# A change to a kernel

A Trainium2 kernel in raw Bass. Each change is traced through the code before it is run; then its result is given, and at the end why.

## The inputs

From the reference program:

~~~python
D_MODEL = 1024
BATCH = 1
SEQ = 256
DEPTH = 2
POOL_WINDOWS = (2, 4, 8, 16)
N_POOL_GROUPS = len(POOL_WINDOWS)
POOL_WIDTH = D_MODEL // 2
POOL_GROUP = POOL_WIDTH // N_POOL_GROUPS
RET_HEADS = 4
RET_QK_DIM = 64
RET_V_DIM = 128
RET_WIDTH = RET_HEADS * RET_V_DIM
RET_CHUNK = 128
ROPE_BASE = 10000.0
AB_SPLITS = (POOL_WIDTH,
             POOL_WIDTH + RET_HEADS * RET_QK_DIM,
             POOL_WIDTH + 2 * RET_HEADS * RET_QK_DIM,
             POOL_WIDTH + 2 * RET_HEADS * RET_QK_DIM + RET_WIDTH)
AB_IN = POOL_WIDTH + 2 * RET_HEADS * RET_QK_DIM + 2 * RET_WIDTH
AB_OUT_IN = POOL_WIDTH + RET_WIDTH
HGRN_HEADS = 8
HGRN_EXPAND = 128
HGRN_FDIM = HGRN_HEADS * HGRN_EXPAND
HGRN_V_DIM = D_MODEL // HGRN_HEADS
HGRN_CHUNK = 32
C_SPLITS = (HGRN_FDIM, 2 * HGRN_FDIM, 2 * HGRN_FDIM + D_MODEL)
C_IN = 2 * HGRN_FDIM + 2 * D_MODEL
PEER_HEADS = 8
PEER_NKEYS = 128
PEER_EXPERTS = PEER_NKEYS * PEER_NKEYS
PEER_KEY_DIM = 256
PEER_HALF = PEER_KEY_DIM // 2
def setup_inputs(seed=0):
    out = dict(first_inputs(seed))
    for name, value in second_inputs(seed + 1).items():
        if name != "x":
            out[name + "_2"] = value
    return out
def setup_inputs(seed=0):
    import zlib
    import numpy as np
    out = dict(_drawn_inputs(seed))
    spreads = {}
    factors = {'pool_scale': 3.306, 'ret_norm_g': 3.698, 'hgrn_norm_g': 4.118}
    for name, (base, spread) in spreads.items():
        noise = np.random.default_rng([zlib.crc32(name.encode()), seed]).standard_normal(out[name].shape)
        drawn = base * np.exp(spread * noise) if base else spread * noise
        out[name] = jnp.asarray(drawn.astype(out[name].dtype))
    for name, factor in factors.items():
        out[name] = (out[name] * factor).astype(out[name].dtype)
    return out
~~~

## The kernel

This version passes the check below. Parts that the changes do not touch are left out, as marked.

~~~python
from contextlib import ExitStack
import numpy as np
import concourse.bass as bass
from concourse import mybir
F32 = mybir.dt.float32
F32R = mybir.dt.float32r
BF16 = mybir.dt.bfloat16
FP16 = mybir.dt.float16
U32 = mybir.dt.uint32
ALU = mybir.AluOpType
ACT = mybir.ActivationFunctionType
AX = mybir.AxisListType.X
P = 128
D = 1024
DC = D // P
T = 256
NT = T // P
# ... lines 18 to 23 left out
KEYS = 128
# ... lines 25 to 43 left out
SG, SR, SP_ = 4, 6, 64
SH = SG * SR
SW = SH * SP_
DN_ALPHA = 4.0 ** 0.25
# ... lines 48 to 61 left out
class Slab:
    def __init__(self, base, turn=None):
        self.base, self.turn = base, turn
    def __add__(self, n):
        return Slab(self.base + n, self.turn)
    def __sub__(self, n):
        return Slab(self.base - n, self.turn)
    @property
    def slot(self):
        return self.base % SLOTS
    def index(self, less=0):
        n = self.base - less
        return n if self.turn is None else self.turn * SLOTS + n
    def half(self):
        return self.base // 2 if self.turn is None else self.turn // 2 * SLOTS + self.base // 2
    def round(self, times=1, more=0):
        n = (self.base // SLOTS) * times + more
        return n if self.turn is None else self.turn * times + n
class Steps:
    def __init__(self, eng, sem):
        self.eng, self.sem, self.n = eng, sem, 0
    def do(self, ins):
        ins.then_inc(self.sem, 1)
        self.n += 1
    def join(self):
        self.eng.wait_ge(self.sem, self.n)
class Kernel:
    def __init__(self, nc, ctx, dram, out, stages):
# ... lines 90 to 92 left out
        self.count = {}
        for name, n, kind in STREAM:
            if STAGE_OF[name] not in stages:
                continue
            self.count[name] = n
# ... lines 98 to 105 left out
        def ps(name, shape):
            return ctx.enter_context(nc.psum_tensor(name, shape, F32))
        self.sem_names = []
        def sem(name):
            self.sem_names.append(name)
            return ctx.enter_context(nc.semaphore(name))
# ... lines 112 to 117 left out
        self.big = sb("work", [P, KEYS * T])
# ... lines 119 to 121 left out
        self.oh1 = self.oh1_all[:, :, :, :]
        self.pairs = sb("pairs_of_i1_i2", [P, 2, T, 2], FP16)
        self.i1, self.i2 = self.pairs[:, 0, :, :], self.pairs[:, 1, :, :]
        self.oh2_all = sb("gated_onehot_i2", [P, 2, PARTS, GB, EARLY], FP16)
        self.oh2 = self.oh2_all[:, :, :, :, :]
        self.mask2 = sb("mask_i2", [P, GB, EARLY], FP16)
        self.gate_all = sb("pairs_of_gate", [P, 3 * T * 2], FP16)
        self.gate = self.gate_all[:, 0:PARTS * T * 2].rearrange("p (b n t two) -> p b n t two", b=BATCHES, n=PARTS, t=GB)
        self.rest = self.oh2.rearrange("p j n t i -> p (j n t i)")[:, 0:2 * T].bitcast(F32)
        self.neg_i1 = sb("neg_i1", [P, T])
        self.ident = sb("ident", [P, P])
        self.iota_b = sb("iota_fp16", [P, P], FP16)
# ... lines 134 to 140 stand in the diff
        self.used = sem("slab_used")
        self.evac = sem("column_evacuated")
        self.const = sem("ident_loaded")
        self.iota = sem("iota_loaded")
        self.xload = sem("x_loaded")
        self.param = [sem(f"norm_param{i}_loaded") for i in range(3)]
        self.dve_step = sem("dve_step")
        self.act_step = sem("act_step")
# ... lines 149 to 155 stand in the diff
        self.rms_in = sem("rms_input_ready")
        self.meta_ready = sem("meta_normed")
        self.var = sem("variance_ready")
        self.sq = sem("squares_ready")
        self.std = sem("std_ready")
        self.stored = sem("output_stored")
        self.keys = sem("keys_loaded")
        self.meta = sem("meta_loaded")
        self.s_full = sem("scores_full")
        self.s_evac = sem("scores_evacuated")
        self.m_ready = sem("gate_max_subtracted")
# ... lines 167 to 187 left out
    def cols(self, s):
# ... lines 189 to 195 left out
    def rows(self, s, more=0):
# ... lines 197 to 205 left out
    def gate_pass(self, layer, late):
        if late:
            return self.col, EARLY, self.gates_before(layer, 1)
        return self.acc, 0, self.gates_before(layer, 0)
class Waits:
    def __init__(self, eng):
        self.eng, self.seen = eng, {}
    def next(self, sem, n=1):
        self.skip(sem, n)
        self.eng.wait_ge(sem, self.seen[sem.name])
    def skip(self, sem, n):
        self.seen[sem.name] = self.seen.get(sem.name, 0) + n
    def count(self, sem):
        return self.seen.get(sem.name, 0)
G_AT = (0, 2 * D, 4 * D)
NORMED = 6 * D
JUNK = 9 * D
# ... lines 223 to 230 left out
def view(t, at, *shape, p=P):
    n = int(np.prod(shape))
    v = t[0:p, at:at + n]
    if len(shape) == 1:
        return v
    names = "abcd"[:len(shape)]
    sizes = dict(zip(names[1:], shape[1:], strict=True))
    return v.rearrange(f"p ({' '.join(names)}) -> p {' '.join(names)}", **sizes)
class Lay:
    def __init__(self, k, at, end=KEYS * T):
        self.k, self.at, self.end = k, at, end
    def __call__(self, *shape, p=P):
        v = view(self.k.big, self.at, *shape, p=p)
        self.at += int(np.prod(shape))
        assert self.at <= self.end, (self.at, self.end)
# ... lines 246 to 249 left out
def sync_program(k, sp):
    w = Waits(sp)
    def put(name, s, n):
        if s.turn is not None or s.base >= SLOTS:
            sp.wait_ge(k.lo[s.slot], s.round())
        src = k.d[name][:, n, :] if name[0] == "v" else k.d[name][n, :, :]
        sp.dma_start(k.ring[s.slot][:, :], src).then_inc(k.load[s.slot], 16)
    def stream(name, at=0, to=None):
        first = k.first[name]
        to = k.count[name] if to is None else to
# ... lines 260 to 267 left out
    def row(name, dst, i, sem):
        src = k.d[name][i:i + 1, :]
        sp.dma_start(dst, src.to_broadcast([P, src.shape[1]])).then_inc(sem, 16)
    def load(dst, name, i):
        sp.dma_start(dst, k.d[name]).then_inc(k.mload[i], 16)
    def params(stage, between=lambda: None):
        def one_row(src, dst, sem):
            row(*src[:1], dst, src[1], sem)
# ... lines 276 to 279 left out
        def norm(slot, gain, bias=None):
            one_row(gain, view(k.big, G_AT[slot], D), k.param[slot])
            if bias:
                one_row(bias, view(k.big, G_AT[slot] + D, D), k.param[slot])
        if stage == "ab":
            ab = MixAB(k)
            for dst, name in ((ab.cos, "cos"), (ab.sin, "sin"), (ab.count, "pool_count"), (ab.pool_w, "pool_w"),
                              (ab.pool_scale, "pool_scale"), (ab.decay, "ret_decay")):
                one(dst, name, 0)
            one_row(("ret_g", 0), ab.gain, k.mload[0])
# ... lines 290 to 292 left out
        elif stage == "c":
# ... lines 294 to 298 left out
            one(c.gain, "hgrn_g", 1)
# ... lines 300 to 313 left out
    def peer(n):
# ... lines 315 to 317 left out
        if n:
            sp.wait_ge(k.h_part, k.parts_before(f"peer{layer}"))
        keys = view(k.big, KEYT, HP, KEYS)
        for quad in range(4):
            cut = slice(quad * 4, quad * 4 + 4)
# ... lines 323 to 340 left out
    sp.dma_start(view(k.big, JUNK, P), k.d["iota"]).then_inc(k.iota, 16)
# ... lines 342 to 345 left out
    def slab_between():
        nonlocal opened, calls
        calls += 1
        if calls >= 3 and opened < k.count[head]:
# ... lines 350 to 359 left out
    for t in range(NT):
        src = view(k.big, NORMED + t * D, D) if k.stages[-1] in ("s", "peer2") else k.h[:, t, :]
        for half in range(2):
            cut = slice(half * 512, (half + 1) * 512)
            sp.wait_ge(k.h_part, 4 * len(k.stages) - 3 + 2 * t + half)
            sp.dma_start(k.out[t * P:(t + 1) * P, cut], src[:, cut]).then_inc(k.stored, 16)
# ... lines 366 to 370 left out
def gpsimd_program(k, pool):
# ... lines 372 to 378 left out
    def stage(name, count):
        run(name, 0, count // SLOTS)
        some(name, count - count % SLOTS, count)
# ... lines 382 to 386 left out
    for name in k.stages:
        if name[:4] == "peer":
            peer(int(name[4]))
        else:
            for part in PARTS_OF[name]:
# ... lines 392 to 394 left out
                if k.first[part]:
                    stage(part, k.count[part])
                else:
                    some(part, 1, k.count[part])
class Tensor:
# ... lines 400 to 408 left out
    def bank_free(self, s):
        k = self.k
        if s.base >= SLOTS and k.cols_before[s.base - SLOTS + 1]:
            self.pe.wait_ge(k.evac, k.cols(s - (SLOTS - 1)))
    def features(self, s, n=T, fresh=False, at=0, bank=None):
        k = self.k
        bank = k.col[s.slot] if bank is None else bank
# ... lines 416 to 423 left out
        ins.then_inc(k.used, 1)
    def wide(self, s, c, banks, at=0):
        k = self.k
        self.slab_ready(s)
        for t in range(NT):
            cut = slice(at + t * P, at + (t + 1) * P)
            for half in range(2):
                n = slice(half * 512, (half + 1) * 512)
                ins = self.split_matmuls(banks[t * 2 + half][:, :], (k.x_hi[:, c, cut], k.x_lo[:, c, cut]),
                                         (k.w_hi[s.slot][:, n], k.w_lo[s.slot][:, n]), c == 0, c == DC - 1)
        ins.then_inc(k.used, 1)
    def rows(self, s, y_hi, y_lo, start, stop):
        k = self.k
        self.slab_ready(s)
        for t in range(NT):
            for half in range(2):
                cut, n = slice(t * P, (t + 1) * P), slice(half * 512, (half + 1) * 512)
                ins = self.split_matmuls(k.acc[t * 2 + half][:, :], (y_hi[:, cut], y_lo[:, cut]),
                                         (k.w_hi[s.slot][:, n], k.w_lo[s.slot][:, n]), start, stop,
                                         skip_group_check=True)
        ins.then_inc(k.used, 1)
# ... lines 445 to 449 left out
    def transpose_x(self, src, meta, parts, busy):
# ... lines 451 to 457 left out
        for t in range(NT):
            self.keep_busy(busy[t])
            for half in range(2):
                if parts:
                    pe.wait_ge(k.h_part, parts - 4 + 2 * t + half + 1)
                for c in range(4):
                    ins = pe.transpose(k.acc[t * 2 + half][:, c * P:(c + 1) * P],
                                       src[t][:, (4 * half + c) * P:(4 * half + c + 1) * P], k.ident[:, :])
                ins.then_inc(k.xt, 1)
        self.keep_busy(busy[NT])
    def peer(self, layer):
        k, pe, w = self.k, self.pe, self.w
        first = k.first[f"wq{layer}"]
        q = view(k.big, QT, HP, T)
        keys = view(k.big, KEYT, HP, KEYS)
        def scores(quad):
            w.next(k.keys, 16)
            pe.wait_ge(k.evac, k.cols_before[first + 4 * quad + 4])
            for t in range(NT):
                if quad >= 2:
                    w.next(k.s_evac)
                for j in range(4):
                    hp = quad * 4 + j
                    ins = pe.matmul(k.acc[(2 * quad + t) % 4][:, j * KEYS:(j + 1) * KEYS], q[:, hp, t * P:(t + 1) * P],
# ... lines 482 to 499 left out
        for t in range(NT):
            pe.transpose(k.misc[:, t * P:(t + 1) * P], r.i1[t], k.ident[:, :])
            pe.transpose(k.acc[0][:, t * P:(t + 1) * P], r.gate[t], k.ident[:, :])
            ins = pe.transpose(k.acc[0][:, T + t * P:T + (t + 1) * P], r.i2[t], k.ident[:, :])
# ... lines 504 to 506 left out
        def gates(b, late, wait=True):
# ... lines 508 to 551 left out
        self.row_slab(Slab(values), start=True)
# ... lines 553 to 564 left out
    def row_tail(self, end):
        k, pe = self.k, self.pe
        last = end - 1
        self.row_slab(Slab(end - SLOTS))
        def part(n, t, half):
            slot = n % SLOTS
            cut, cols = slice(t * P, (t + 1) * P), slice(half * 512, (half + 1) * 512)
            return self.split_matmuls(k.acc[t * 2 + half][:, :], (k.c_hi[slot][:, cut], k.c_lo[slot][:, cut]),
                                      (k.w_hi[slot][:, cols], k.w_lo[slot][:, cols]), False, n == last,
                                      skip_group_check=True)
        for n in (last - 1, last):
# ... lines 576 to 579 left out
        ins.then_inc(k.tile_full, 1)
        for half in range(2):
            part(last - 1, 1, half).then_inc(*((k.used, 1) if half else (k.half_done, 1)))
            part(last, 1, half).then_inc(*((k.used, 1) if half else (k.tile_full, 1)))
    def row_stage(self, name, count, at=0, to=None):
        for n in range(at, count - SLOTS if to is None else to):
            self.row_slab(Slab(self.k.first[name] + n), n == 0)
        if to is None:
            self.row_tail(self.k.first[name] + count)
def tensor_program(k, pe):
# ... lines 590 to 592 left out
    for name in k.stages:
        if name == "s" or k.after_s(name):
            src = [view(k.big, NORMED + t * D, D) for t in range(NT)]
        else:
            src = [k.h[:, t, :] for t in range(NT)]
        meta = view(k.big, NORMED + 2 * D, D, p=META) if name == "s" else None
        e.transpose_x(src, meta, k.parts_before(name), BUSY[name])
# ... lines 600 to 605 left out
class Scalar:
# ... lines 607 to 609 left out
        self.own = Steps(act, k.act_step)
    def split_lead(self, s):
        k, act = self.k, self.act
        if s.turn is None and s.base >= k.total:
            return
        if s.turn is not None or s.base >= SLOTS:
            act.wait_ge(k.used, s.index(SLOTS - 1))
        act.wait_ge(k.load[s.slot], s.round(16, 16))
        act.activation(k.w_hi[s.slot][:, :], k.ring[s.slot][:, :], ACT.Copy).then_inc(k.hi[s.slot], 1)
    def column(self, s, dst, func=ACT.Copy, n=T, src=None):
        k, act = self.k, self.act
        act.wait_ge(k.used, s.index(-1))
        src = k.col[s.slot][:, 0:n] if src is None else src(k.col[s.slot])
        act.activation(dst, src, func).then_inc(k.evac, 1)
        self.split_lead(s + self.AHEAD)
    def leads(self, first, count):
        for n in range(count):
            self.split_lead(Slab(first + n + self.AHEAD))
    def wide(self, last, parts, sem):
        k, act = self.k, self.act
        act.wait_ge(k.used, last + 1)
        for bank, dst, func in parts:
# ... lines 632 to 635 left out
        self.act.activation(k.x_hi[:, :, 0:META], k.misc[:, 0:DC * META].rearrange("p (c t) -> p c t", c=DC),
                            ACT.Copy).then_inc(k.xhi, 1)
    def lead_x(self, tiles, at=0):
        k, act, w = self.k, self.act, self.w
        for t in tiles:
            for half in range(2):
                w.next(k.xt)
                act.activation(k.x_hi[:, 4 * half:4 * half + 4, at + t * P:at + (t + 1) * P],
                               k.acc[t * 2 + half][:, :].rearrange("p (c t) -> p c t", c=4), ACT.Copy)\
                   .then_inc(k.xhi, 1)
    def std(self, src, dst, bias=0.0):
# ... lines 647 to 665 stand in the diff
        for half in range(2):
            self.w.next(k.rms_in)
            self.square(k.h[:, t, half * 512:(half + 1) * 512], 2 * t + half)
        self.tile_std(t)
    def finish(self, name, end):
        k, act = self.k, self.act
        after = k.stages[k.stages.index(name) + 1:][:1]
        act.activation(k.small[:, 46:47], k.small[:, 47:48], ACT.Sqrt)
        if after == ("s",):
            self.w.next(k.meta, 16)
            self.square(MixS(k).meta, 2 * NT)
            self.tile_std(NT)
        self.split_lead(Slab(end))
        if name in RMS_AFTER:
            for t in range(NT):
                self.tile_squares(t)
            if after:
                self.lead_x([0])
                self.split_lead(Slab(end + 1))
# ... lines 685 to 707 stand in the diff
            self.lead_x(range(NT), at=META)
    def peer(self, layer):
        k, act, w = self.k, self.act, self.w
        first = k.first[f"wq{layer}"]
        q = view(k.big, QT, HP, T)
        scores = view(k.big, SCORES, NT, HP * KEYS)
        def evacuate(quad):
            for t in range(NT):
                w.next(k.s_full)
                act.activation(scores[:, t, quad * 512:(quad + 1) * 512], k.acc[(2 * quad + t) % 4][:, :], ACT.Copy)\
                   .then_inc(k.s_evac, 1)
# ... lines 719 to 723 left out
        act_of = view(k.big, 0, KEYS, T)
# ... lines 725 to 740 left out
        act.activation(k.neg_i1[:, :], k.misc[:, 0:T], ACT.Copy, scale=-1.0).then_inc(k.i1_ready, 1)
# ... lines 742 to 750 left out
        def coef_lead(s):
            act.wait_ge(k.used, s.index(SLOTS - 1))
# ... lines 753 to 758 left out
        def onehots(b):
            act.wait_ge(k.g_full, b.index() + (k.gates_before(layer, 1) - 1))
            for t in range(GB):
                at = bass.ds(b.index() * GB + t, 1)
                act.activation(k.oh1[:, 1, t, :], k.iota_b[:, :], ACT.Abs, bias=k.neg_i1[:, at])\
                   .then_inc(k.oh1_abs, 1)
            act.wait_ge(k.oh1_abs, b.half() * GB + (k.scalar_onehots(layer) + 1) * GB)
            act.activation(k.oh1[:, 1, :, :], k.oh1[:, 1, :, :], ACT.Relu, bias=1.0, scale=-1.0)\
               .then_inc(k.oh1_ready, 1)
        def late(n, i=None):
            s = Slab(values + n + self.AHEAD, i)
            self.split_lead(s)
# ... lines 771 to 786 left out
        self.split_lead(Slab(at))
        coef_lead(Slab(at))
        with act.Fori(0, (VREST - SLOTS) // SLOTS) as i:
            for p in range(1, SLOTS + 1):
                self.split_lead(Slab(at + p, i))
                coef_lead(Slab(at + p, i))
        for n in range(KEYS - (VREST - SLOTS) % SLOTS, KEYS):
            self.split_lead(Slab(values + n))
            coef_lead(Slab(values + n))
class Route:
    def __init__(self, k):
# ... lines 798 to 805 left out
        self.half = lay(HEADS, TOPK).bitcast(U32)
        self.half_b = lay(SELS).bitcast(BF16).rearrange("p (n two) -> p n two", two=2)
        self.sums = [lay(HEADS) for _ in range(NT)]
class Vector:
    def __init__(self, k, dve):
        self.k, self.dve, self.w = k, dve, Waits(dve)
        self.own = Steps(dve, k.dve_step)
# ... lines 813 to 815 left out
        self.dve.tensor_tensor(k.x_lo[:, :, 0:META], k.misc[:, 0:DC * META].rearrange("p (c t) -> p c t", c=DC),
                               k.x_hi[:, :, 0:META].bitcast(F32), ALU.subtract).then_inc(k.x_ready, 1)
    def rest_x(self, at=0, lead=None):
        k, dve, w = self.k, self.dve, self.w
        before = w.count(k.xhi)
        for half in range(2):
            for t in range(NT):
                dve.wait_ge(k.xhi, before + (3 if half == 0 and t else 2 * t + half + 1))
                cut = (slice(None), slice(4 * half, 4 * half + 4), slice(at + t * P, at + (t + 1) * P))
                dve.tensor_tensor(k.x_lo[cut], k.acc[t * 2 + half][:, :].rearrange("p (c t) -> p c t", c=4),
                                  k.x_hi[cut].bitcast(F32), ALU.subtract).then_inc(k.x_ready, 1)
# ... lines 827 to 845 stand in the diff
        self.own.do(dve.reciprocal(k.small[:, 12 + t:13 + t], k.small[:, 8 + t:9 + t]))
        self.own.join()
    def layer_norm(self, slot, last, rms_next):
# ... lines 849 to 893 stand in the diff
            self.rms_norm(0, 2)
            self.mean_square(1)
            self.rest_meta()
            self.rms_norm(1, 2)
        else:
            scale(1, 1)
            self.w.skip(k.h_part, 4)
    def finish_rms(self, name, last):
        slot = 0 if name == "s" else 1
        for t in range(NT):
# ... lines 904 to 910 stand in the diff
    def mean_square(self, t):
        k, dve, own = self.k, self.dve, self.own
        sums = k.small[:, 40 + 2 * t:41 + 2 * t]
        if t < NT:
            self.w.next(k.sq, 2)
            own.do(dve.tensor_tensor(sums, sums, k.small[:, 41 + 2 * t:42 + 2 * t], ALU.add))
            own.join()
        else:
            self.w.next(k.sq)
        dve.tensor_scalar(k.small[:, 4 + t:5 + t], sums, 1.0 / D, RMS_EPS, ALU.mult, ALU.add).then_inc(k.var, 1)
    def rms_norm(self, t, slot):
# ... lines 922 to 925 left out
        for half in range(2):
            cut = slice(half * 512, (half + 1) * 512)
            self.w.next(k.rms_in)
            dve.scalar_tensor_tensor(view(k.big, NORMED + t * D + half * 512, 512), k.h[:, t, cut],
                                     k.small[:, 12 + t:13 + t], view(k.big, G_AT[slot], D)[:, cut],
                                     ALU.mult, ALU.mult).then_inc(k.h_part, 1)
    def norm_meta(self):
# ... lines 933 to 936 left out
        self.dve.scalar_tensor_tensor(view(k.big, NORMED + NT * D, D, p=META), MixS(k).meta,
                                      k.small[0:META, 12 + NT:13 + NT], view(k.big, G_AT[2], D)[0:META, :],
                                      ALU.mult, ALU.mult).then_inc(k.meta_ready, 1)
    def coef_early(self, src, s):
        k, dve = self.k, self.dve
        dve.tensor_copy(k.c_hi[s.slot][:, :], src).then_inc(k.coef_h, 1)
        self.coef_rest(src, s)
    def coef(self, src, s):
        k, dve = self.k, self.dve
        dve.wait_ge(k.used, s.index(SLOTS - 1))
        dve.tensor_copy(k.c_hi[s.slot][:, :], src).then_inc(k.coef_h, 1)
        dve.wait_ge(k.coef_h, k.rows(s, 1))
        dve.tensor_tensor(k.c_lo[s.slot][:, :], src, k.c_hi[s.slot][:, :].bitcast(F32),
                          ALU.subtract).then_inc(k.coef[s.slot], 1)
    def coef_rest(self, src, s):
        k, dve = self.k, self.dve
        dve.wait_ge(k.coef_h, k.rows(s, 1))
        dve.tensor_tensor(k.c_lo[s.slot][:, :], src, k.c_hi[s.slot][:, :].bitcast(F32),
                          ALU.subtract).then_inc(k.coef[s.slot], 1)
    def top16(self, rows, top, index):
        dve, own = self.dve, self.own
# ... lines 958 to 972 left out
    def route(self, t):
        k, dve, own = self.k, self.dve, self.own
        r = Route(k)
        scores = view(k.big, SCORES, NT, HP, KEYS)
        cand = view(k.big, CAND, HEADS, TOPK * TOPK)
# ... lines 978 to 981 left out
        own.do(dve.tensor_tensor(cand.rearrange("p h (a b) -> p h a b", a=TOPK),
                                 halves[:, :, 0, :].unsqueeze(3).to_broadcast(shape),
                                 halves[:, :, 1, :].unsqueeze(2).to_broadcast(shape), ALU.add))
# ... lines 985 to 987 left out
        own.do(dve.tensor_copy(r.sums[t], best[:, :, 0]))
        own.join()
        dve.tensor_tensor(best, best, r.sums[t].unsqueeze(2).to_broadcast([P, HEADS, TOPK]), ALU.subtract)\
           .then_inc(k.m_ready, 1)
        pick = view(k.big, PICK, SELS * TOPK // 2).bitcast(BF16).rearrange("p (n a) -> p n a", a=TOPK)
        heads = pick.rearrange("p (h k) a -> p h k a", k=TOPK)
        pairs = [P, SELS, TOPK // 2, 2]
        for half, dst in enumerate((r.i1[t], r.i2[t])):
# ... lines 996 to 1009 left out
            own.do(dve.tensor_reduce(dst, pick, AX, ALU.add))
            own.join()
    def peer(self, layer):
        k, dve, w, own = self.k, self.dve, self.w, self.own
# ... lines 1014 to 1017 left out
        for t in range(NT):
            w.next(k.e_ready)
            gate = r.gate[t].rearrange("p (h k) -> p h k", h=HEADS)
            own.do(dve.tensor_reduce(r.sums[t], gate, AX, ALU.add))
            own.join()
            own.do(dve.reciprocal(r.sums[t], r.sums[t]))
            own.join()
            dve.tensor_tensor(gate, gate, r.sums[t].unsqueeze(2).to_broadcast([P, HEADS, TOPK]), ALU.mult)\
# ... lines 1026 to 1029 left out
        own.do(dve.tensor_copy(k.i2, k.acc[0][:, T:2 * T].unsqueeze(2).to_broadcast([P, T, 2])))
        left = k.rest.rearrange("p (b t) -> p b t", t=GB)
        own.do(dve.tensor_scalar(k.rest, k.acc[0][:, 0:T], GATE_UNIT, None, ALU.mult))
# ... lines 1033 to 1039 left out
        experts = view(k.big, 0, KEYS, T)
        def onehots(b, late, wait=True):
# ... lines 1042 to 1130 left out
def vector_program(k, dve):
    e = Vector(k, dve)
    e.own.do(dve.memset(k.small[:, :], 1.0))
    e.own.join()
    e.own.do(dve.memset(k.small[:, 49:50], LN_EPS))
    dve.wait_ge(k.iota, 16)
    e.own.do(dve.tensor_copy(k.iota_b[:, :], view(k.big, JUNK, P)))
    dve.wait_ge(k.xload, 16 * NT)
    for name in k.stages:
        e.rest_x(META if name == "s" else 0, lead=Slab(0) if name == k.stages[0] else None)
        if name[:4] == "peer":
            e.peer(int(name[4]))
            last = k.first[f"v{name[4]}"] + KEYS - 1
        else:
            MIXERS[name](k).vector(e)
            last = k.first[f"{name}_out"] + k.count[f"{name}_out"] - 1
        if name in RMS_AFTER:
            e.finish_rms(name, last)
        else:
# ... lines 1150 to 1152 left out
            e.layer_norm({"ab": 0, "c": 2}.get(name, 1), last, before_s)
def scalar_program(k, act):
    e = Scalar(k, act)
    act.wait_ge(k.dve_step, 1)
    for t in range(NT):
        e.lead_x([t])
        e.split_lead(Slab(t))
    e.split_lead(Slab(NT))
    for name in k.stages:
        if name[:4] == "peer":
            e.peer(int(name[4]))
            end = k.first[f"v{name[4]}"] + KEYS
        else:
            MIXERS[name](k).scalar(e)
            end = k.first[f"{name}_out"] + k.count[f"{name}_out"]
            e.leads(k.first[f"{name}_out"] + MIXERS[name].OUT_AHEAD,
                    k.count[f"{name}_out"] - MIXERS[name].OUT_AHEAD - SLOTS)
        e.finish(name, end)
class MixAB:
    HALF = 32
    PAD = 16
    CONSTS = 7
    OUT_AHEAD = 4
    def __init__(self, k):
# ... lines 1177 to 1181 left out
        self.count = lay(POOLG, T)
# ... lines 1183 to 1185 left out
        self.gain = lay(RH * P)
# ... lines 1187 to 1198 left out
        self.var, self.std, self.inv = lay(NT * RH), lay(NT * RH), lay(NT * RH)
        self.y = lay(8, T)
    def tensor(self, e):
# ... lines 1202 to 1214 left out
        for g in range(POOLG):
            ins = pe.matmul(k.acc[g // 2][:, g % 2 * T:(g % 2 + 1) * T], self.pool_w[:, g, :],
# ... lines 1217 to 1221 left out
        for h in range(RH):
            rows = slice(h * self.HALF, (h + 1) * self.HALF)
            for src, to, out in ((0, slice(0, T), slice(0, T)), (1, slice(P, T), slice(T, T + P))):
                for half in range(2):
                    r = self.rot[half]
                    ins = pe.matmul(k.acc[h][:, out], r[rows, 1, src * P:(src + 1) * P], r[rows, 0, to],
# ... lines 1228 to 1233 left out
        for h in range(RH):
            cut = slice(h * P, (h + 1) * P)
# ... lines 1236 to 1252 left out
    def scalar(self, e):
# ... lines 1254 to 1265 left out
        act.activation(k.small[:, 46:47], k.small[:, 47:48], ACT.Sqrt)
        e.std(self.var, self.std)
# ... lines 1268 to 1275 left out
    def vector(self, e):
        k, dve, w, own = self.k, e.dve, e.w, e.own
# ... lines 1278 to 1286 left out
        end = self.PAD + T
        for j in range(POOLG):
            for g in range(j, POOLG):
                at = self.PAD - (2 ** (g + 1) - 2 ** (j + 1))
                src = self.u if j == 0 else self.win[(j - 1) % 2]
                own.do(dve.tensor_tensor(self.win[j % 2][:, g, at:end], src[:, g, at:end],
                                         src[:, g, at - 2 ** j:end - 2 ** j], ALU.add))
            own.join()
            own.do(dve.tensor_tensor(self.pooled[:, j, :], self.win[j % 2][:, j, self.PAD:], self.count[:, j, :],
# ... lines 1296 to 1303 left out
        for n, (half, table) in enumerate(((0, self.cos), (1, self.sin), (1, self.cos), (0, self.sin))):
# ... lines 1305 to 1309 left out
        dve.tensor_tensor(self.rot[1], self.prod[2], self.prod[3], ALU.add).then_inc(m["rope_ready"], 1)
        split(4, 5, 6)
        w.next(m["pool_mixed"])
        for g in range(POOLG):
            ins = dve.tensor_scalar(self.y[:, g, :], k.acc[g // 2][:, g % 2 * T:(g % 2 + 1) * T],
# ... lines 1315 to 1318 left out
        for h in range(RH):
            w.next(m["ret_scores"])
            dve.tensor_tensor(self.probs[:, h, :], k.acc[h][:, 0:3 * P], self.decay[:, h, :], ALU.mult)\
# ... lines 1322 to 1326 left out
        own.do(dve.tensor_tensor(self.g, self.g, self.gain.unsqueeze(1).to_broadcast([P, NT, RH * P]), ALU.mult))
# ... lines 1328 to 1336 left out
        dve.tensor_scalar(self.var, self.mean_var[:, :, 1], LN_EPS, None, ALU.add).then_inc(k.var, 1)
        e.coef(self.y[:, SLOTS, :], Slab(out + SLOTS))
        w.next(k.std)
        own.do(dve.reciprocal(self.inv, self.std))
        own.join()
        for pair in range(2):
# ... lines 1343 to 1348 left out
            cut = slice(2 * pair * P, 2 * (pair + 1) * P)
# ... lines 1350 to 1354 left out
class MixC:
# ... lines 1356 to 1358 left out
    def __init__(self, k):
# ... lines 1360 to 1365 left out
        self.gain = lay(CH)
# ... lines 1367 to 1383 left out
        self.msq, self.var, self.std, self.inv = (lay(NT * CH) for _ in range(4))
# ... lines 1385 to 1390 left out
    def outer_banks(self, t):
        k, gate = self.k, self.k.first["c_gate"]
        spare = [k.col[(gate + n) % SLOTS] for n in (3, 4)]
        return [k.misc, spare[0], *([k.acc[2], k.acc[3]] if t == 0 else [spare[1]])]
# ... lines 1395 to 1399 left out
    def tensor(self, e):
# ... lines 1401 to 1405 left out
        for c in range(DC):
            e.wide(Slab(first + 16 + c), c, k.acc)
# ... lines 1408 to 1415 left out
        for t in range(NT):
            for h in range(CH):
                cut = slice(t * P, (t + 1) * P)
                ins = pe.matmul(self.block(k.acc, t, h), self.f[:, h, cut], self.q[:, h, cut],
# ... lines 1420 to 1425 left out
        for t in range(NT):
            for h in range(CH):
                ins = pe.transpose(self.block(k.acc, t, h), self.b[:, h, t * P:(t + 1) * P], k.ident[:, :])
# ... lines 1429 to 1431 left out
        def intra(t):
            for h in range(CH):
                pe.matmul(self.block(k.acc, t, h), self.probs[:, t, h, :], self.v[:, t, h * P:(h + 1) * P],
                          start=h % 4 == 0, stop=False, skip_group_check=True)
        def outers(group):
# ... lines 1437 to 1440 left out
            for h in range(half * 4, half * 4 + 4):
                for n, bank in zip(self.chunks(t), self.outer_banks(t), strict=True):
                    rows = slice(n % self.PER_TILE * CCH, (n % self.PER_TILE + 1) * CCH)
# ... lines 1444 to 1446 left out
        def cross(group):
            t, half = self.GROUPS[group]
            pe.wait_ge(m["c_state"], self.states_before(group) + len(self.chunks(t)))
            for h in range(half * 4, half * 4 + 4):
                for n in range(max(1, t * self.PER_TILE), (t + 1) * self.PER_TILE):
                    rows = slice(n % self.PER_TILE * CCH, (n % self.PER_TILE + 1) * CCH)
                    ins = pe.matmul(self.block(k.acc, t, h)[rows, :], self.q[:, h, n * CCH:(n + 1) * CCH],
# ... lines 1454 to 1480 left out
    def scalar(self, e):
# ... lines 1482 to 1488 left out
        halves = (slice(0, CH // 2), slice(CH // 2, CH))
# ... lines 1490 to 1494 left out
        def exp(dst, half, ready, scale=1.0):
            act.activation(dst[:, halves[half], :], self.b[:, halves[half], :], ACT.Exp, scale=scale)\
# ... lines 1497 to 1514 left out
        e.wide(first + 16 + DC - 1, [(k.acc[t * 2 + half], self.v[:, t, half * 512:(half + 1) * 512], ACT.Copy)
                                     for t in range(NT) for half in range(2)], m["c_wide"])
        def gates(*ns):
            for n in ns:
                e.column(Slab(first + 24 + n), self.g[:, n, :], ACT.Silu, src=lambda _: self.gate_bank(n)[:, 0:T])
# ... lines 1520 to 1525 left out
        def squares(t):
            w.next(m["c_out"])
            for h in range(CH):
                n = t * CH + h
                ins = act.activation(self.y[:, t, h * P:(h + 1) * P], self.block(k.acc, t, h), ACT.Square,
                                     accum_out=self.msq[:, n:n + 1])
            ins.then_inc(m["c_msq"], 1)
        def std(t):
            cut = slice(t * CH, (t + 1) * CH)
            e.std(self.var[:, cut], self.std[:, cut])
# ... lines 1536 to 1541 left out
    def vector(self, e):
        k, dve, w, own = self.k, e.dve, e.w, e.own
        m = k.m
        before = k.cols_before[k.first["c_in"]]
# ... lines 1546 to 1573 left out
        last = self.b_last.rearrange("p h n -> p (h n)")
# ... lines 1575 to 1585 left out
        for b in range(4):
            w.next(m["c_scores"])
            t, h = divmod(4 * b, CH)
            dve.copy_predicated(self.probs[:, t, h:h + 4, :], self.causal.unsqueeze(1).to_broadcast([P, 4, P]),
                                k.acc[b][:, :].rearrange("p (h c) -> p h c", h=4)).then_inc(m["c_probs"], 1)
        def finish(t):
            cut = slice(t * CH, (t + 1) * CH)
            w.next(m["c_msq"])
            dve.tensor_scalar(self.var[:, cut], self.msq[:, cut], 1.0 / P, LN_EPS, ALU.mult, ALU.add)\
               .then_inc(k.var, 1)
# ... lines 1596 to 1605 left out
        for group, (t, half) in enumerate(self.GROUPS):
# ... lines 1607 to 1631 left out
class MixS:
    XS = SW // P
    CONVS = XS + 2 * SG
    TAPS, SC_TAPS = 4, 3
# ... lines 1636 to 1663 left out
        self.after = lay(P)
        self.dt_bias, self.a_log, self.d_skip = lay(SH), lay(SH), lay(SH)
        self.gain = lay(self.XS)
# ... lines 1667 to 1675 left out
        self.sums = lay(3, NT + 1, SH)
        self.t = [lay(NT + 1, SH) for _ in range(5)]
        self.msq, self.var, self.std, self.inv = (lay(NT * SG) for _ in range(4))
# ... lines 1679 to 1703 left out
    def tensor(self, e):
# ... lines 1705 to 1707 left out
        before = k.cols_before[first]
# ... lines 1709 to 1721 left out
        def gate_slab(s, j):
# ... lines 1723 to 1736 left out
            ins.then_inc(k.used, 1)
# ... lines 1738 to 1858 left out
    def scalar(self, e):
# ... lines 1860 to 1862 left out
        before = k.cols_before[first]
        last = self.TAPS - 1
# ... lines 1865 to 1872 left out
        def last_tap(n):
            act.wait_ge(k.used, first + n + 1)
            if n > SLOTS:
                act.wait_ge(m["s_silu"], n - SLOTS)
            act.activation(self.conv[n % SLOTS], k.col[(first + n) % SLOTS][:, 0:TM], ACT.Copy,
                           scale=self.conv_w[:, n - 1, last:last + 1]).then_inc(m["s_tap"], 1)
        def gate(q):
            for t, bank in enumerate(self.gate_banks(first)):
                if t == 0:
                    w.next(m["s_z"])
                else:
                    act.wait_ge(k.used, first + self.INS + 4 * q + 4)
                act.activation(self.z[:, t, q * 512:(q + 1) * 512], bank[:, :], ACT.Copy).then_inc(m["s_zc"], 1)
        def squares(t):
            w.next(m["s_gated"])
            for g in range(SG):
                ins = act.activation(self.x[:, t, self.group(g)], self.y[:, t, self.group(g)], ACT.Square,
                                     accum_out=self.msq[:, t * SG + g:t * SG + g + 1])
            ins.then_inc(m["s_msq"], 1)
        w.next(k.mload[2], 16 * self.LOADS)
        for n in range(self.SLABS):
            if 2 <= n <= self.INS:
                silu(n - 1)
            if n == 3:
                w.next(m["s_dtb"])
                act.activation(self.a_log, self.a_log, ACT.Exp).then_inc(m["s_exps"], 1)
                act.activation(self.t[1], self.t[0], ACT.Exp, scale=-1.0).then_inc(m["s_exps"], 1)
# ... lines 1900 to 1902 left out
            if n == 8:
                w.next(m["s_diff"])
                act.activation(self.sums, self.sums, ACT.Exp).then_inc(m["s_exp2"], 1)
# ... lines 1906 to 1927 left out
        for g in range(SG):
            for t in range(NT):
                at = t * SG + g
                ins = act.activation(self.y[:, t, self.group(g)], self.y[:, t, self.group(g)], ACT.Copy,
                                     scale=self.inv[:, at:at + 1])
            ins.then_inc(m["s_y"], 1)
        def evacuate(b):
            w.next(m["s_yT"])
            for c in range(2):
                i = 2 * b + c
                ins = act.activation(self.yT[:, i, :], self.banks[b % 4][:, c * T:(c + 1) * T], ACT.Copy,
                                     scale=self.gain[:, i:i + 1])
# ... lines 1940 to 1949 left out
    def per_head(self, s, rows=P):
        return s.unsqueeze(2).to_broadcast([rows, s.shape[1], SP_])
    def vector(self, e):
        k, dve, w, own = self.k, e.dve, e.w, e.own
# ... lines 1954 to 1956 left out
        before = k.cols_before[first]
# ... lines 1958 to 1964 left out
        def conv(n):
            w.next(m["s_tap"])
            out, col, last = self.conv[n % SLOTS], k.col[(first + n) % SLOTS], self.TAPS - 1
# ... lines 1968 to 1996 left out
        def states(g):
# ... lines 1998 to 2004 left out
            dve.tensor_tensor(self.state[:, 1, cut], self.state[:, 1, cut], psum[1], ALU.add).then_inc(m["s_state"], 1)
# ... lines 2006 to 2043 left out
        def add_group(n):
# ... lines 2045 to 2050 left out
            dve.tensor_tensor(y, y, k.misc[:, 0:self.GW], ALU.add).then_inc(m["s_ysum"], 1)
        def short_copy(g):
            at = first + self.GATED + 3 * g
            dve.wait_ge(k.used, at + 1)
            dve.tensor_copy(self.sc_c, k.col[at % SLOTS][:, 0:self.SC_N]).then_inc(k.evac, 1)
        def short_conv(g):
            at = first + self.GATED + 3 * g + 1
            x, y = k.col[at % SLOTS][:, 0:self.SC_N], self.sc_y[:, g, :]
            dve.wait_ge(k.used, at + 1)
# ... lines 2060 to 2069 left out
        def short_gate(g):
            at = first + self.GATED + 3 * g + 2
            dve.wait_ge(k.used, at + 1)
# ... lines 2073 to 2083 left out
        for n in range(self.SLABS + 2):
# ... lines 2085 to 2094 left out
            if n == 4:
# ... lines 2096 to 2098 left out
                dve.tensor_scalar(self.t[2], z, 1.0, None, ALU.add).then_inc(m["s_w"], 1)
# ... lines 2100 to 2158 left out
            if n == self.SILU + 4:
                w.next(m["s_msq"], NT)
                dve.tensor_scalar(self.var, self.msq, 1.0 / self.GW, RMS_EPS, ALU.mult, ALU.add).then_inc(k.var, 1)
# ... lines 2162 to 2164 left out
            if n == 0:
                dve.wait_ge(k.used, first + 1)
# ... lines 2167 to 2169 left out
            if n == self.SLABS:
                w.next(k.std)
                dve.reciprocal(self.inv, self.std).then_inc(k.rms_in, 1)
# ... lines 2173 to 2201 left out
def arrange(inputs):
# ... lines 2203 to 2205 left out
    half = [np.concatenate([np.arange(at + h * 64 + lo, at + h * 64 + lo + 32) for h in range(RH)])
            for lo in (0, 32) for at in (512, 768)]
# ... lines 2208 to 2235 left out
    count = np.arange(1, T + 1)
# ... lines 2237 to 2281 left out
~~~

## The check

Each version is built for the chip and then run in the instruction-level simulator with its race detector on. The run must end, and the outputs must be finite and agree with the reference within bounds. A version can fail by a data race, a semaphore race, a deadlock, NaN or inf, wrong values, a read of memory that it has not written, or a refusal by the build. The simulator fills memory that was never written with NaN and refuses most reads of bytes that still belong to an earlier tile.

## Change 1, to the kernel above

~~~diff
--- before.py
+++ after.py
@@ -134,7 +134,8 @@
         self.small = sb("small", [P, 128])
         self.col = [ps(f"col{i}", [P, 512]) for i in range(SLOTS)]
         self.misc = ps("misc", [P, 512])
-        self.acc = [ps(f"acc{i}", [P, 512]) for i in range(4)]
+        self.acc_all = ps("acc", [P, 4 * 512])
+        self.acc = [self.acc_all[:, i * 512:(i + 1) * 512] for i in range(4)]
         self.load = [sem(f"slab_loaded{i}") for i in range(SLOTS)]
         self.hi = [sem(f"hi_ready{i}") for i in range(SLOTS)]
         self.lo = [sem(f"lo_ready{i}") for i in range(SLOTS)]
@@ -149,7 +150,7 @@
         self.h_part = sem("h_part_ready")
         self.tile_full = sem("tile_summed_in_psum")
         self.half_done = sem("half_of_slab_done")
-        self.mean = sem("mean_ready")
+        self.mean = sem("row_sum_ready")
         self.xt = sem("x_transposed")
         self.xhi = sem("x_hi_ready")
         self.x_ready = sem("x_ready")
@@ -647,19 +648,21 @@
         k, act = self.k, self.act
         self.w.next(k.var)
         act.activation(dst, src, ACT.Sqrt, bias=bias).then_inc(k.std, 1)
-    def centred_squares(self, t):
-        k = self.k
+    def centred_std(self, t):
+        k, act = self.k, self.act
         self.w.next(k.mean)
-        for half in range(2):
-            self.square(k.acc[t * 2 + half][:, :], 2 * t + half, bias=k.small[:, 20 + t:21 + t])
-    def tile_std(self, t, bias=0.0):
-        self.std(self.k.small[:, 4 + t:5 + t], self.k.small[:, 8 + t:9 + t], bias)
-    def square(self, src, n, bias=0.0):
+        self.square(k.acc_all[:, t * D:(t + 1) * D], 2 * t, bias=k.small[:, 16 + t:17 + t], scale=-float(D))
+        act.wait_ge(k.sq, self.w.count(k.sq))
+        act.activation(k.small[:, 8 + t:9 + t], k.small[:, 40 + 2 * t:41 + 2 * t], ACT.Sqrt, bias=k.small[:, 49:50],
+                       scale=1.0 / D ** 3).then_inc(k.std, 1)
+    def tile_std(self, t):
+        self.std(self.k.small[:, 4 + t:5 + t], self.k.small[:, 8 + t:9 + t])
+    def square(self, src, n, bias=0.0, scale=1.0):
         k, act, rows, cols = self.k, self.act, src.shape[0], src.shape[1]
         if self.w.count(k.sq):
             act.wait_ge(k.sq, self.w.count(k.sq))
-        act.activation(view(k.big, JUNK, cols, p=rows), src, ACT.Square, bias=bias, accum_out=k.small[0:rows, 40 + n:41 + n])\
-           .then_inc(k.sq, 1)
+        act.activation(view(k.big, JUNK, cols, p=rows), src, ACT.Square, bias=bias, scale=scale,
+                       accum_out=k.small[0:rows, 40 + n:41 + n]).then_inc(k.sq, 1)
         self.w.skip(k.sq, 1)
     def tile_squares(self, t):
         k = self.k
@@ -685,23 +688,15 @@
                 self.lead_x([1])
                 self.split_lead(Slab(end + 2))
             return
-        eps = k.small[:, 49:50]
+        self.centred_std(0)
+        self.split_lead(Slab(end + 1))
+        self.centred_std(1)
         if after != ("s",):
-            for t in range(NT):
-                self.centred_squares(t)
-            for t in range(NT):
-                self.tile_std(t, eps)
-            self.split_lead(Slab(end + 1))
             self.lead_x([0])
             self.lead_x([1])
             self.split_lead(Slab(end + 2))
         else:
-            for t in range(NT):
-                self.centred_squares(t)
-                if t:
-                    self.tile_std(0, eps)
-                self.split_lead(Slab(end + 1 + t))
-            self.tile_std(1, eps)
+            self.split_lead(Slab(end + 2))
             self.lead_meta()
             for t in range(NT):
                 self.tile_squares(t)
@@ -827,19 +822,14 @@
                 if lead is not None and half == t == 0:
                     split_rest(k, dve, lead)
         w.skip(k.xhi, 4)
-    def add_residual(self, t, half, last, alpha, sums=False, saved=False):
-        k, dve, own = self.k, self.dve, self.own
+    def add_residual(self, t, half, last):
+        k, dve = self.k, self.dve
         if half == 0:
             self.w.next(k.tile_full)
         elif t:
             dve.wait_ge(k.used, last + 1)
         acc, h = k.acc[t * 2 + half][:, :], k.h[:, t, half * 512:(half + 1) * 512]
-        ins = dve.scalar_tensor_tensor(h if saved else acc, h, alpha, acc, ALU.mult, ALU.add,
-                                       accum_out=k.small[:, 16 + 2 * t + half:17 + 2 * t + half] if sums else None)
-        if saved:
-            ins.then_inc(k.rms_in, 1)
-        else:
-            own.do(ins)
+        dve.scalar_tensor_tensor(h, h, 1.0, acc, ALU.mult, ALU.add).then_inc(k.rms_in, 1)
     def inverse_std(self, t):
         k, dve = self.k, self.dve
         self.w.next(k.std)
@@ -849,45 +839,35 @@
         k, dve, own = self.k, self.dve, self.own
         gain, bias = view(k.big, G_AT[slot], D), view(k.big, G_AT[slot] + D, D)
         means = self.w.count(k.mean)
-        def residual(t, half):
-            self.add_residual(t, half, last, DN_ALPHA, sums=True)
-        def minus_mean(t):
+        def residual(t):
+            self.w.next(k.tile_full)
+            if t:
+                dve.wait_ge(k.used, last + 1)
+            acc = k.acc_all[:, t * D:(t + 1) * D]
+            dve.scalar_tensor_tensor(acc, k.h[:, t, :], DN_ALPHA, acc, ALU.mult, ALU.add,
+                                     accum_out=k.small[:, 16 + t:17 + t]).then_inc(k.mean, 1)
+            self.w.skip(k.mean, 1)
+        def centre(t):
+            dve.wait_ge(k.mean, means + t + 1)
+            own.do(dve.tensor_scalar(k.small[:, 20 + t:21 + t], k.small[:, 16 + t:17 + t], -1.0 / D, None, ALU.mult))
             own.join()
-            dve.tensor_scalar(k.small[:, 20 + t:21 + t], k.small[:, 16 + 2 * t:17 + 2 * t],
-                              k.small[:, 17 + 2 * t:18 + 2 * t], -1.0 / D, ALU.add, ALU.mult).then_inc(k.mean, 1)
-            self.w.skip(k.mean, 1)
-        def centre(t, half):
-            self.w.next(k.sq)
-            dve.wait_ge(k.mean, means + t + 1)
-            acc = k.acc[t * 2 + half][:, :]
-            own.do(dve.scalar_tensor_tensor(acc, acc, k.small[:, 20 + t:21 + t], gain[:, half * 512:(half + 1) * 512],
-                                            ALU.add, ALU.mult))
-        def variance(t):
-            dve.tensor_scalar(k.small[:, 4 + t:5 + t], k.small[:, 40 + 2 * t:41 + 2 * t],
-                              k.small[:, 41 + 2 * t:42 + 2 * t], 1.0 / D, ALU.add, ALU.mult).then_inc(k.var, 1)
+            own.do(dve.scalar_tensor_tensor(k.h[:, t, :], k.acc_all[:, t * D:(t + 1) * D], k.small[:, 20 + t:21 + t],
+                                            gain, ALU.add, ALU.mult))
         def scale(t, half):
-            cut, acc = slice(half * 512, (half + 1) * 512), k.acc[t * 2 + half][:, :]
-            dve.scalar_tensor_tensor(k.h[:, t, cut], acc, k.small[:, 12 + t:13 + t], bias[:, cut], ALU.mult, ALU.add)\
-               .then_inc(k.rms_in if rms_next else k.h_part, 1)
-        residual(0, 0)
-        residual(0, 1)
-        minus_mean(0)
-        residual(1, 0)
+            cut = slice(half * 512, (half + 1) * 512)
+            dve.scalar_tensor_tensor(k.h[:, t, cut], k.h[:, t, cut], k.small[:, 12 + t:13 + t], bias[:, cut],
+                                     ALU.mult, ALU.add).then_inc(k.rms_in if rms_next else k.h_part, 1)
+        residual(0)
         self.w.next(k.param[slot], 32)
-        centre(0, 0)
-        residual(1, 1)
-        minus_mean(1)
-        centre(0, 1)
-        variance(0)
-        centre(1, 0)
-        centre(1, 1)
-        variance(1)
-        own.join()
+        centre(0)
+        residual(1)
         self.inverse_std(0)
         scale(0, 0)
         scale(0, 1)
+        centre(1)
         self.inverse_std(1)
         scale(1, 0)
+        self.w.skip(k.sq, NT)
         if rms_next:
             self.mean_square(0)
             scale(1, 1)
@@ -904,7 +884,7 @@
             for half in range(2):
                 if t and half:
                     self.mean_square(0)
-                self.add_residual(t, half, last, 1.0, saved=True)
+                self.add_residual(t, half, last)
         self.rms_norm(0, slot)
         self.mean_square(1)
         self.rms_norm(1, slot)
~~~

### Trace

1. The hunks, in order.
   - PSUM: four `acc` tensors become `acc_all` `[P, 2048]`, with `acc[i]` as 512-column slices.
   - `mean` gets a new name string.
   - Scalar: `centred_squares` and its `tile_std` become `centred_std`, touching `small` 16+t, 40+2t, 8+t and JUNK (now 1024 columns), and `mean`, `sq`, `std`. `square` gains `scale`.
   - `finish`: new order of `centred_std` and `split_lead`.
   - Vector: `add_residual` keeps only the saved form. `layer_norm` works on whole tiles, centres into `k.h`, and drops the `sq` and `var` handshakes.
   - `finish_rms`: fewer arguments.

2. Does PSUM still fit, and does each `acc[i]` stay on one bank? 2048 fp32 are 8192 bytes, four banks, as before. The tensors allocated ahead of it are `[P, 512]`, one bank each, so slice i starts on a bank boundary. Uses such as `k.acc[t * 2 + half][:, :]` slice a view again, and matmul outputs remain within 512 columns.

3. Are the wide operands legal? `residual` takes `k.h` from SBUF and `acc` from PSUM: one PSUM tensor input, an fp32 output, 1024 columns over two banks. The Trainium skill's advanced-details page states that trn2 can read several banks in one instruction, and the one-bank limit is stated for matmul. ScalarE's 4K PSUM free limit covers 1024. `centre` has PSUM `acc` and SBUF `gain`, again one PSUM tensor.

4. `tile_full`. `row_tail` increments it after tile 0 and again at `part(last, 1, 0)`: two per stage. `residual(0)` and `residual(1)` each call `next`: two. The second increment covers only bank 2, but `residual(1)` also executes `dve.wait_ge(k.used, last + 1)`, and the last `part(last, 1, 1)` increments `used`. Banks 2 and 3 are complete. Tile 0 was already read in both halves after one `tile_full`; the loop body at 576 to 579 is left out.

5. `mean`. With M before the stage, `residual(0)` makes M+1 and `residual(1)` makes M+2. Scalar consumes one per `centred_std`. Vector's `centre(0)` waits M+1 and `centre(1)` waits M+2. The increment sits on the instruction that writes both `acc` and the sum, so both are complete. Two per stage matches two `skip`s.

6. `sq`. Let the count before be S. Scalar adds one per tile, S+2. `act.wait_ge(k.sq, self.w.count(k.sq))` follows `skip`, so it waits S+1 for tile 0 and S+2 for tile 1 before Sqrt reads the accumulator column. Vector does `self.w.skip(k.sq, NT)`, also S+2, before `mean_square(0)` takes two more. `tile_squares(0)` makes exactly S+4. The meta square comes before both centred squares; Vector's matching lines are left out and outside the diff.

7. `std` and `var`. Both sides of the layer-norm `var` handshake disappear: `variance` and the two `tile_std` calls. `std` still gets one increment per tile, matched by `inverse_std(0)` and `(1)`.

8. Arithmetic. Square sees -1024·x + sum, that is -1024·(x - mean). Its square summed over 1024 columns is D²·D·var = D³·var. Sqrt with scale 1/D³ = 2^-30 and bias LN_EPS gives sqrt(var + eps). The scale factors are powers of two. Even with |x| near 100, terms near 1e10 and a sum near 1e13 are finite. `centre` uses `-1.0 / D` times the sum, then gain; `scale` multiplies by the inverse and adds bias. The value equals the old one.

9. Same-engine order on Vector. `centre(0)` issues the small `tensor_scalar`, joins, then writes `h[0]` under `own.do`. `inverse_std(0)` waits `std`, issues the reciprocal and joins, which covers the `h[0]` write as well. `scale(0, 0)` and `scale(0, 1)` then read complete data. For tile 1, `centre(1)` joins similarly and `inverse_std(1)` joins before `scale(1, 0)` and `scale(1, 1)`. Writing `h[0]` after `residual(0)` read it is ordered by the M+1 wait, and `h[1]` by M+2.

10. Does anyone overwrite `acc` early? The next `transpose_x` waits `h_part` per half. For tile 0 that follows `inverse_std(0)`, so Scalar's square and Vector's `centre(0)` are both complete. Tile 1 follows in the same way through `inverse_std(1)`. In the rms path `h_part` comes later still.

11. Does the wider JUNK view hit live data? It covers `big` columns 9D to 10D. The layout lines are left out. `self.square(MixS(k).meta, 2 * NT)` already writes D columns from JUNK, though on the META rows, and it runs while S constants are loaded. JUNK writes follow each other only after a `sq` wait. After PEER, `mean` follows Vector's last coefficient reads and, through Vector's `coef_h` waits, Scalar's own. A prefetched parameter at 9.5D cannot be excluded from print but looks unlikely.

12. Can moving `split_lead(Slab(end + 1))` before `centred_std(1)` deadlock? With `SLOTS` = 3 (eight banks less five), its `used` wait is end - 1, met before the final matmuls. Its load must not wait in sync for this layer norm's `h_part`. The order of stream and key loads is partly left out. The old S branch already placed this split before `tile_std(0)`, but that does not settle the other stages.

13. Two engines on banks 0 and 1. After M+1 Scalar's Square reads `acc_all[:, 0:1024]`. Vector runs one tiny instruction, then `centre(0)` reads the same banks; the old `self.w.next(k.sq)` is gone. Scalar needs roughly a microsecond, so these reads overlap. Neither writes: `centre` now writes `k.h`, so the old write-after-read hazard is gone. The Trainium skill's PSUM page says that even two reads of one bank and quadrant collide on silicon, and `centre(1)` can do the same with banks 2 and 3, though `residual(1)` and `inverse_std(0)` often delay it. As a memory race by values there is none. Whether the simulator's detector counts read against read is not decided by the printed lines.

14. Small columns. Scalar's reads of 16+t finish before `std`, hence before the next stage's residual. Column 40+2t is rewritten in `tile_squares` only after `rms_in`, which follows the `std` that read it. Column 8+t is rewritten after `var` in `tile_std` and after `mean` in `centred_std`, each time following the joined reciprocal.

15. Weighing. Counts, arithmetic and joins agree. The riskiest new access is `centre(0)` reading banks 0 and 1 beside Scalar's Square: ordered against every writer by `dve.wait_ge(k.mean, means + t + 1)`, but not against the other reader. If the check flags bank sharing by readers, B is met first. A deadlock through the moved split is a smaller risk. The forecast is a narrow pass, since the outputs in the simulator should be right.

Verdict before the run: it passes the check (chance of passing: 57 in 100).

### Result

The version failed with a data race.

~~~text
PsumBankConflict: PSUM bank conflict (core 0): DVE READ(acc) and the earlier Activation READ(acc) both use PSUM bank 4, partitions 0-31, and nothing orders them: the earlier instruction is Activation instruction #47 and engine DVE is only synchronized with Activation instructions through #44.
Prior Instruction I-1431 : ACT Activation wait:S[row_sum_ready]>=1 out=[dt.float32@work_set+9216:[[32768, 128], [1, 1024]], dt.float32@small_set+40:[[128, 128], [1, 1]]] in=[dt.float32@acc_set:[[2048, 128], [1, 1024]], dt.float32@small_set+16:[[128, 128], [1, 1]], -1024, 0] func=ActivationFunctionType.Square  update:S[squares_ready]++1
Current Instruction I-14633 : DVE TensorScalarPtr wait:S[dve_step]>=50 out=[dt.float32@h_tok_set:[[2048, 128], [1, 1024]]] in=[dt.float32@acc_set:[[2048, 128], [1, 1024]], dt.float32@small_set+20:[[128, 128], [1, 1]], dt.float32@work_set:[[32768, 128], [1, 1024]]] op0=AluOpType.add reverse0=False op1=AluOpType.mult reverse1=False apply_transpose=False is_tensor_scalar_addr=False is_scalar_tensor_tensor=True is_tensor_tensor_scan=False negate_second_output=False  update:S[dve_step]++1
~~~

## Trying a fix

Step 13 found it: DVE TensorScalarPtr I-14633 is `centre(0)` reading `acc_all`; Activation #47, I-1431, is Scalar's Square. Both read bank 4, and DVE is synchronized only through #44. Each `centre` must take its tile's `sq` count, replacing the final skip.

~~~diff
--- before.py
+++ after.py
@@ -852,4 +852,5 @@
             own.do(dve.tensor_scalar(k.small[:, 20 + t:21 + t], k.small[:, 16 + t:17 + t], -1.0 / D, None, ALU.mult))
             own.join()
+            self.w.next(k.sq)
             own.do(dve.scalar_tensor_tensor(k.h[:, t, :], k.acc_all[:, t * D:(t + 1) * D], k.small[:, 20 + t:21 + t],
                                             gain, ALU.add, ALU.mult))
@@ -868,5 +869,4 @@
         self.inverse_std(1)
         scale(1, 0)
-        self.w.skip(k.sq, NT)
         if rms_next:
             self.mean_square(0)
~~~

`centre(0)` waits S+1 and `centre(1)` S+2, each after its tile's Square, so no two engines read those banks together. The count still ends at S+2. Square 1 needs only M+2, which follows `centre(0)`, whose wait needs Square 0 alone: no cycle. The remaining risks are the left-out meta count, a prefetch under the wider JUNK view, and the moved `split_lead`. They weigh less than the closed fault. Chance of passing: 85 in 100.

The patched version passed the check.

The run confirms that one `sq` wait per tile orders the reads; the wider JUNK view and moved `split_lead` raised no fault. The patched version was not run on a chip. It cures the fault and gives up the overlap of `centre` with its tile's Square. "must take its tile's `sq` count": a wait for that tile's `std` would order them too. "Square 1 needs only M+2": it also waits on `sq`, behind `split_lead`. Where Vector takes the meta square's `sq` count stands in left-out lines, so the counts S+1 and S+2 rest partly on lines not printed.

## Why change 1 failed

The deciding rule comes from the Trainium skill's PSUM page, and the check enforces it: two engines may not be on one bank and quadrant at once, reads against reads included. Before the change, `self.w.next(k.sq)` at the head of each `centre(t, half)` protected these reads. The page measured `PSUM_COLLISION`, status 1004 and wrong read data for such pairs, so on a chip the same is to be expected where they overlap.

The trace in hindsight. Step 13 found the exact pair and then let it go: "Whether the simulator's detector counts read against read is not decided by the printed lines." The PSUM page, which the same step cites, treats two such reads as a collision, and that was enough to call a fault. Step 15 named the missing order between the readers but still forecast a pass.

Step 13 also says that `residual(1)` and `inverse_std(0)` "often delay" `centre(1)`. A delay is not an order: `inverse_std(0)` waits for the tile 0 Sqrt, which stands before the second Square in Scalar's queue, so it gives no order for that pair. Tile 1 has the same fault, though the message names only tile 0. The step's "banks 0 and 1" are indices into `acc`; the message counts from bank 4, after three `col` banks and `misc`.

The deadlock risk of step 12 did not occur: the patched version keeps `split_lead(Slab(end + 1))` before `centred_std(1)` and passes.

To carry over. When a change drops a cross-engine wait because the later instruction no longer writes PSUM, check whether both engines still access the same bank and quadrant. Reads of one bank and quadrant by two engines need an order too, even when one semaphore releases both.
